# A change to a kernel

A Trainium2 kernel in raw Bass for eight cores. Each change is traced through the code before it is run; then its result is given, and at the end why.

## The inputs

From the reference program:

~~~python
D_MODEL = 2048
BATCH = 1
SEQ = 512
DEPTH = 1
MIX_WIDTH = D_MODEL
GLA_HEADS = 4
GLA_DV = MIX_WIDTH // 2 // GLA_HEADS
GLA_DK = GLA_DV // 2
GLA_RANK = 16
GLA_TAU = 16.0
GLA_CHUNK = 64
ATT_HEADS = 16
ATT_HD = (MIX_WIDTH - GLA_HEADS * GLA_DV) // ATT_HEADS
DILATED_PATTERNS = ((128, 1), (512, 4), (2048, 16))
PEER_NKEYS = 128
PEER_EXPERTS = PEER_NKEYS * PEER_NKEYS
PEER_HEADS = 8
PEER_TOPK = 16
PEER_DQ = 256
PEER_TOKEN_BLOCK = 64
EPS = 1e-6
NEG = -1e30
GLA_QK = GLA_HEADS * GLA_DK
GLA_V = GLA_HEADS * GLA_DV
ATT_W = ATT_HEADS * ATT_HD
IN_SPLITS = (GLA_QK, GLA_QK, GLA_V, GLA_V, GLA_RANK, GLA_RANK, ATT_W, ATT_W, ATT_W)
IN_WIDTH = sum(IN_SPLITS)
kernel_name = "hymba_gla_dilated_peer_encoder"
_drawn_inputs = setup_inputs
def setup_inputs(seed: int = 0) -> dict:
    key = jax.random.key(seed)
    ks = jax.random.split(key, 20)
    nrm = lambda k, shape, scale: jax.random.normal(k, shape, jnp.float32) * scale
    L = DEPTH
    return {
        "x": nrm(ks[0], (BATCH, SEQ, D_MODEL), 1.0),
        "norm1_g": 1.0 + nrm(ks[1], (L, D_MODEL), 0.02),
        "w_in": nrm(ks[2], (L, D_MODEL, IN_WIDTH), D_MODEL ** -0.5),
        "gla_gate_up_f": nrm(ks[3], (L, GLA_RANK, GLA_QK), GLA_RANK ** -0.5),
        "gla_gate_bias_f": nrm(ks[4], (L, GLA_QK), 0.1),
        "gla_gate_up_b": nrm(ks[5], (L, GLA_RANK, GLA_QK), GLA_RANK ** -0.5),
        "gla_gate_bias_b": nrm(ks[6], (L, GLA_QK), 0.1),
        "gla_norm_g": 1.0 + nrm(ks[7], (L, GLA_DV), 0.02),
        "att_norm_g": 1.0 + nrm(ks[8], (L, ATT_W), 0.02),
        "w_out": nrm(ks[9], (L, MIX_WIDTH, D_MODEL), MIX_WIDTH ** -0.5),
        "norm2_g": 1.0 + nrm(ks[10], (L, D_MODEL), 0.02),
        "peer_w_q": nrm(ks[11], (L, D_MODEL, PEER_HEADS * PEER_DQ), D_MODEL ** -0.5),
        "peer_sub_keys": nrm(ks[12], (L, PEER_HEADS, 2, PEER_NKEYS, PEER_DQ // 2), (PEER_DQ // 2) ** -0.5),
        "peer_u": nrm(ks[13], (L, PEER_EXPERTS, D_MODEL), D_MODEL ** -0.5),
        "peer_v": nrm(ks[14], (L, PEER_EXPERTS, D_MODEL), 0.5),
        "final_norm_g": 1.0 + nrm(ks[15], (D_MODEL,), 0.02),
    }
def setup_inputs(seed=0):
    import zlib
    import numpy as np
    out = dict(_drawn_inputs(seed))
    spreads = {}
    factors = {}
    for name, (base, spread) in spreads.items():
        noise = np.random.default_rng([zlib.crc32(name.encode()), seed]).standard_normal(out[name].shape)
        drawn = base * np.exp(spread * noise) if base else spread * noise
        out[name] = __import__('jax').numpy.asarray(drawn.astype(out[name].dtype))
    for name, factor in factors.items():
        out[name] = (out[name] * factor).astype(out[name].dtype)
    return out
~~~

## The kernel

This version passes the check below. Parts that the changes do not touch are left out, as marked.

~~~python
from contextlib import ExitStack
import concourse.bass as bass
import numpy as np
from concourse import mybir
F32 = mybir.dt.float32
F32R = mybir.dt.float32r
U32 = mybir.dt.uint32
ALU = mybir.AluOpType
ACT = mybir.ActivationFunctionType
AX = mybir.AxisListType
CORES = 8
P = 128
# ... lines 13 to 17 left out
D = 2048
# ... lines 19 to 21 left out
ATT_HEADS, HD = 16, 64
PAIRS = ATT_HEADS // 2
NKEYS, PEER_HEADS, TOPK = 128, 8, 16
# ... lines 25 to 28 left out
LOW = -3.0e38
BLOCK = 512
# ... lines 31 to 38 left out
def places(name):
    return tuple(m for m, n in enumerate(ORDER) if n == name)
M_AV, M_GV = (places("av0"), places("av1")), (places("gv0"), places("gv1"))
M_GATE, M_GK, M_AK, M_AB, M_XT = places("gate")[0], places("gk"), places("ak"), places("ab"), places("xt")
M_GQ, M_GR0, M_GR1, M_AQ0, M_AQ1 = OWN_JOBS = (places("gq"), places("gr0"), places("gr1"), places("aq0"), places("aq1"))
OWN_BANKS = (4, 5, 4, 5, 4)
HEAD_BANKS = (3, 0, 1, 2)
M_OG, M_OA, M_Q = places("og"), places("oa"), places("q")[0]
H_END = M_OA[-1]
SPLIT = sorted([M_GATE, *M_GK, *M_AK, *M_AB, *M_XT, *M_AV[0], *M_AV[1]])
# ... lines 49 to 54 stand in the diff
TURN_Q = (M_Q + LAST,) + tuple(min(M_Q + 4 * b + 4, NTILES - 1) for b in range(1, HEAD_BLOCKS))
KEY_Q = (M_Q + LAST,) + tuple(min(M_Q + 4 * b + 5, NTILES - 1) for b in range(1, HEAD_BLOCKS))
WARM_UP = 26
EARLY_DOTS = 4
EIGHT = TOPK // 2
ROUNDS = HEAD_BLOCKS * TOPK
H_BANKS, ATT_BANKS = (0, 1), (2, 3)
N2_BANKS = (6, 7, 0, 1)
GATHERS = [("u", r) for r in range(TOPK)]
for _r in range(ROUNDS - TOPK):
    GATHERS += [("v", _r), ("u", _r + TOPK)]
GATHERS += [("v", _r) for _r in range(ROUNDS - TOPK, ROUNDS)]
# ... lines 67 to 71 left out
C_COUNT = C_LATER + TT
# ... lines 73 to 75 left out
BLOCK_TOKENS = 2 * OWN
# ... lines 77 to 102 left out
RING = 9
# ... lines 104 to 111 left out
FREE_AFTER = {RING: M_AB[2], RING + 1: M_AB[2], RING + 2: M_AB[3], RING + 3: M_AB[3], PART_0: M_AB[0], PART_4: M_AB[0],
# ... lines 113 to 120 left out
def all_places():
    free, found = [(-1, p) for p in range(RING)] + [(m, p) for p, m in FREE_AFTER.items()], []
# ... lines 123 to 137 left out
class Chain:
    def __init__(self, eng, sem):
        self.eng, self.sem, self.n = eng, sem, 0
    def __call__(self, ins):
        self.after(self.mark(ins))
    def mark(self, ins):
        self.n += 1
        ins.then_inc(self.sem, 1)
        return self.n
    def after(self, n):
        self.eng.wait_ge(self.sem, n)
def layer(nc, x_t, x_tok, x_own, weights, gate_w, peer_u, peer_v, sub_keys, table, gate_up, gate_mask, gate_add, scan_mask, dist, count,
          gain_f, out):
    with ExitStack() as ctx:
        def sb(name, shape, dt=F32):
            return ctx.enter_context(nc.sbuf_tensor(name, shape, dt))
        def sem(name):
            return ctx.enter_context(nc.semaphore(name))
        psum = ctx.enter_context(nc.psum_tensor("psum", [P, 8, T], F32))
# ... lines 157 to 198 left out
        at = work[0:OWN, 5888:6144].rearrange("p (b d q) -> p b d q", b=2, d=2)
# ... lines 200 to 219 left out
        x_out, gain_f_t, gain_row = work[:, 0:1024], work[:, 1024:2048], work[0:1, 3072:5120]
# ... lines 221 to 227 left out
        tk_in, tk_cut = [tk(n).rearrange("p (c k) -> p c k", c=2) for n in (0, 1)]
        pair_sum, pair_cut = tk(2), tk(3)
        picked = tk(4, 512).rearrange("p (c a b) -> p c a b", a=TOPK, b=TOPK)
        tiny = tk(6).rearrange("p (n k) -> p n k", k=TOPK)
        val, idx, idx_f = tiny[:, 0:2], tiny[:, 2:4].bitcast(U32), tiny[:, 4:6]
        top, place, place_2, place_f = tiny[:, 6], tiny[:, 8].bitcast(U32), tiny[:, 9:11].bitcast(U32), tiny[:, 11:13]
        sel, expert_f = tiny[:, 13:15], tiny[:, 15]
        q_t = tk(7)
        experts = tk(8)[:, 0:ROUNDS].bitcast(U32)
        gates, dots, weight, gelu = [tk(8)[:, 64 * n:64 * n + 64] for n in (1, 2, 3)] + [tk(9)[:, 0:64]]
        top_exp = tk(9)[:, 64:64 + ROUNDS]
        count_up = const[:, C_COUNT:C_COUNT + TOPK]
        small = tk(9)[:, 192:208]
        ss, r2, tk_neg, tk_sum, tk_inv = small[:, 0:2], small[:, 4:5], small[:, 5:6], small[:, 6:7], small[:, 7:8]
        ss_f, r_f, unused_root = small[:, 8:10], small[:, 12:13], small[:, 13:14]
        s_raw = [sem(f"s_raw{n}") for n in range(SLOTS)]
        s_gather = [sem(f"s_gather{n}") for n in range(FIRST_ONCE)]
        s_first_hi, s_first_lo, s_gain_table = sem("s_first_hi"), sem("s_first_lo"), sem("s_gain_table")
        s_w_hi, s_w_lo, s_tile_done = sem("s_w_hi"), sem("s_w_lo"), sem("s_tile_done")
        s_table, s_gate_tables, s_att_tables, s_late_tables = [sem(n) for n in (
            "s_table", "s_gate_tables", "s_att_tables", "s_late_tables")]
        s_ones, s_act_hi, s_act_lo, s_own_x = sem("s_ones"), sem("s_act_hi"), sem("s_act_lo"), sem("s_own_x")
        s_x_square, s_x_added, s_r_sums, s_inverse, s_rms, s_r_twice = [sem(n) for n in (
            "s_x_square", "s_x_added", "s_r_sums", "s_inverse", "s_rms", "s_r_twice")]
        s_vector_step, s_scalar_step, s_pool_step = sem("s_vector_step"), sem("s_scalar_step"), sem("s_pool_step")
        s_rows_taken, s_turned, s_gq, s_gr, s_silu, s_aq_zero, s_aq = [sem(n) for n in (
            "s_rows_taken", "s_turned", "s_gq", "s_gr", "s_silu", "s_aq_zero", "s_aq")]
        s_gate_taken, s_ext, s_z, s_gate_log, s_la, s_cum, s_decay = [sem(n) for n in (
            "s_gate_taken", "s_ext", "s_z", "s_gate_log", "s_la", "s_cum", "s_decay")]
        s_v_rows, s_decayed, s_scores, s_at_copied, s_at_masked = [sem(n) for n in (
            "s_v_rows", "s_decayed", "s_scores", "s_at_copied", "s_at_masked")]
        s_weighed, s_mix, s_mix_hi, s_mix_lo, s_half_mixed, s_mixed = [sem(n) for n in (
            "s_weighed", "s_mix", "s_mix_hi", "s_mix_lo", "s_half_mixed", "s_mixed")]
        s_head_square, s_head_inverse, s_head_rms, s_gla_y = [sem(n) for n in (
            "s_head_square", "s_head_inverse", "s_head_rms", "s_gla_y")]
        s_ak_taken, s_logits, s_biased, s_max, s_probs, s_probs_turned, s_counted, s_prob_sum = [sem(n) for n in (
            "s_ak_taken", "s_logits", "s_biased", "s_max", "s_probs", "s_probs_turned", "s_counted", "s_prob_sum")]
        s_values, s_y_gained, s_y_att = sem("s_values"), sem("s_y_gained"), sem("s_y_att")
        s_att_square, s_att_sum, s_att_inverse, s_att_rms, s_att_out = [sem(n) for n in (
            "s_att_square", "s_att_sum", "s_att_inverse", "s_att_rms", "s_att_out")]
        s_residual, s_h_part, s_h_rows, s_h_turned, s_h_summed, s_h_gain, s_h_square, s_square_folded, s_n2_turned = [sem(n) for n in (
            "s_residual", "s_h_part", "s_h_rows", "s_h_turned", "s_h_summed", "s_h_gain", "s_h_square", "s_square_folded", "s_n2_turned")]
        s_n2_inverse, s_n2_rms, s_n2, s_q_rows, s_q_turned, s_q_t, s_key_scores, s_key_taken = [sem(n) for n in (
            "s_n2_inverse", "s_n2_rms", "s_n2", "s_q_rows", "s_q_turned", "s_q_t", "s_key_scores", "s_key_taken")]
# ... lines 272 to 279 stand in the diff
        def gathered(eng, g):
            n = FIRST_GATHER + g
            eng.wait_ge(s_gather[place_of(n)], 16 * uses(n))
        def buffer(n):
            p = place_of(n)
            if p >= FIRST_PART:
# ... lines 286 to 291 stand in the diff
                if n >= RING:
                    eng.wait_ge(s_tile_done, FREE_AFTER[place_of(n)] + 1)
            elif last < FIRST_GATHER:
# ... lines 295 to 300 left out
                elif m in SPLIT:
                    eng.wait_ge(s_w_lo, SPLIT.index(m))
                else:
                    eng.wait_ge(s_tile_done, m + 1)
            else:
                what, r = GATHERS[last - FIRST_GATHER]
                eng.wait_ge(s_dot if what == "u" else s_v_round, r + 1)
        @block.sync
        def _(sp):
            for n in range(FIRST_GATHER):
                place_free(sp, n)
# ... lines 312 to 314 left out
                elif m in M_XT:
                    src = x_tok[M_XT.index(m)]
                else:
                    src = gate_w if m == M_GATE else weights[m - sum(t < m for t in (M_GATE, *M_XT))]
# ... lines 319 to 327 stand in the diff
            link = Chain(pool, s_pool_step)
            pool.wait_ge(s_x_square, 2)
# ... lines 330 to 334 left out
            nc.gpsimd.tensor_tensor(own_x[:, :, :], act_hi[:, :, 0:OWN].bitcast(F32), act_lo[:, :, 0:OWN].bitcast(F32), ALU.add).then_inc(s_own_x, 1)
# ... lines 336 to 341 left out
            pool.wait_ge(s_mix_lo, HEADS)
            pool.dma_start(dist_t, dist).then_inc(s_att_tables, 16)
# ... lines 344 to 356 stand in the diff
            for g, (what, r) in enumerate(GATHERS):
# ... lines 358 to 363 stand in the diff
        def _(eng):
            link = Chain(eng, s_scalar_step)
            def split(m):
                n, w = turn_of(m), SPLIT.index(m)
# ... lines 368 to 370 left out
                nc.scalar.copy(w_hi[:, w % 2], buffer(n)).then_inc(s_w_hi, 1)
            def root(dst, inverted, count_of, done):
                eng.wait_ge(inverted, count_of)
                nc.scalar.activation(dst, dst, ACT.Sqrt).then_inc(done, 1)
# ... lines 375 to 382 left out
            def value_rows(b):
                eng.wait_ge(s_rms, 1)
                eng.wait_ge(s_tile_done, M_AV[b][-1] + 1)
                for s in range(AT):
                    nc.scalar.activation(vbuf[:, HALF_VALUES * b + BLOCK * s:HALF_VALUES * b + BLOCK * (s + 1)], psum[:, s], ACT.Copy, scale=r_tok[:, s:s + 1]).then_inc(s_v_rows, 1)
# ... lines 388 to 395 left out
            def gate_exps(h):
# ... lines 397 to 406 left out
                nc.scalar.activation(decay[:, n], decay[:, n], ACT.Exp, scale=1.0 / TAU).then_inc(s_decay, 1)
            def copy_at(h):
# ... lines 409 to 413 left out
                for b in range(2):
                    nc.scalar.activation(at[:, b], psum[0:OWN, HEAD_BANKS[h], HALF * b:HALF * b + P].rearrange("p (d q) -> p d q", q=OWN),
                                         ACT.Copy, scale=r_twice[0:OWN, 2 * b:2 * b + 1]).then_inc(s_at_copied, 1)
# ... lines 417 to 424 left out
            def head_rows(b):
                root(g_r[:, b:b + 1], s_head_inverse, b + 1, s_head_rms)
                eng.wait_ge(s_head_rms, b + 1)
                nc.scalar.activation(rows[:, 0:256], psum[:, bank_of(M_GV[b][0]), 0:DV], ACT.Copy, scale=g_r[:, b:b + 1]).then_inc(s_rows_taken, 1)
# ... lines 429 to 431 left out
            def top_exps(b):
                eng.wait_ge(s_top, b + 1)
                nc.scalar.activation(top_exp[:, TOPK * b:TOPK * (b + 1)], top, ACT.Exp, bias=tk_neg, scale=r2, accum_out=tk_sum).then_inc(s_top_exp, 1)
            def squares(i):
                if i:
                    eng.wait_ge(s_x_added, i)
                nc.scalar.activation(sq, buffer(turn_of_features(i)), ACT.Square).then_inc(s_x_square, 1)
            def features_hi(k):
                nc.scalar.activation(act_hi[:, k], buffer(turn_of_features(k // QUARTER))[:, BLOCK * (k % QUARTER):BLOCK * (k % QUARTER + 1)],
                                     ACT.Copy, scale=const[:, C_N1 + k:C_N1 + k + 1]).then_inc(s_act_hi, 1)
# ... lines 442 to 449 left out
            for i in range(QUARTER):
                c = slice(BLOCK * i, BLOCK * (i + 1))
                nc.scalar.copy(w_hi[:, 0, c], buffer(turn_of(0))[:, c]).then_inc(s_first_hi, 1)
# ... lines 453 to 509 left out
            split(M_AK[3])
# ... lines 511 to 515 left out
            for a in range(ALONE, PAIRS):
                exps(a)
            root(a_r, s_att_inverse, 1, s_att_rms)
            for i in range(2):
                eng.wait_ge(s_h_rows, i + 1)
                if i:
# ... lines 522 to 529 stand in the diff
                        eng.wait_ge(s_q_turned, b) if b else eng.wait_ge(s_turned, len(OWN_JOBS) + 2)
                        nc.scalar.copy(rows[:, :], psum[:, bank_of(M_Q + 4 * b)]).then_inc(s_q_rows, 1)
                        if 1 <= b < 3:
                            top_exps(b - 1)
                    if m == TURN_Q[b]:
                        eng.wait_ge(s_q_turned, b + 1)
                        if b:
# ... lines 537 to 542 stand in the diff
                            nc.scalar.activation(n2[:, BLOCK * j:BLOCK * (j + 1)], psum[:, N2_BANKS[j]], ACT.Copy, scale=r2).then_inc(s_n2, 1)
            for b in range(HEAD_BLOCKS):
                if b < 2:
                    top_exps(2 + b)
                c = slice(TOPK * b, TOPK * (b + 1))
                eng.wait_ge(s_dot, TOPK * (b + 1))
                nc.scalar.activation(gelu[:, c], dots[:, c], ACT.Gelu).then_inc(s_gelu, 1)
            for i in range(2):
                eng.wait_ge(s_gain_spread, i + 1)
                nc.scalar.copy(gain_f_t[:, BLOCK * i:BLOCK * (i + 1)], psum[:, 2 + i]).then_inc(s_gain_rows, 1)
            eng.wait_ge(s_n2_rms, 1)
            nc.scalar.activation(unused_root, r2, ACT.Sqrt)
            for i in range(2):
                eng.wait_ge(s_v_round, ROUNDS + i)
                if i:
# ... lines 558 to 563 stand in the diff
                return [w[:, SPLIT.index(m) % 2].rearrange("p (k c) -> p k c", c=columns) for w in (w_hi, w_lo)]
            def column_tile(m):
                hi, lo = parts(m, P)
# ... lines 567 to 582 left out
            def four_columns_tile(m, q):
                hi, lo = parts(m, BLOCK)
                for i in range(QUARTER):
                    between(m, i)
                    k = QUARTER * q + i
                    for j in (3, 0, 1, 2):
                        o, c = psum[:, AB_BANKS[j], 0:SEEN], slice(P * j, P * (j + 1))
                        if k == 0:
                            pe.wait_ge((s_biased, s_counted, s_y_att, s_ak_taken)[j], ALONE)
# ... lines 592 to 657 left out
            def before(m):
# ... lines 659 to 693 left out
                elif m in M_OA:
                    if m == M_OA[0]:
                        pe.wait_ge(s_ak_taken, 2)
                    pe.wait_ge(s_y_gained, M_OA.index(m) + 1)
                elif M_Q <= m < M_Q + QUARTER:
                    pe.wait_ge(s_h_gain, m - M_Q + 1)
                elif m > M_Q + 4 and (m - M_Q) % 4 == 0:
                    pe.wait_ge(s_q_rows, (m - M_Q) // 4 - 1)
            def between(m, k):
# ... lines 703 to 722 left out
                elif m == M_XT[2] and k == 2:
                    turn(3)
                elif m == M_AV[1][1] and k == 1:
# ... lines 726 to 744 stand in the diff
                elif m == M_OG[2]:
                    pair_a(3)
                elif m == M_OA[2]:
                    pair_b(3)
                elif m == M_OG[3]:
                    pair_c(3)
                elif m == M_OA[3]:
                    pair_a(4)
                elif m == M_OG[4]:
                    pair_a(5)
                elif m == M_OG[5]:
                    pair_b(4)
                    pair_a(6)
                elif m == M_OG[6]:
                    pair_c(4)
                    pair_b(5)
                    pair_a(7)
                elif m == M_OG[7]:
                    pair_c(5)
                    pair_b(6)
                elif m == M_OA[4]:
                    pair_c(6)
                    pair_b(7)
                elif m == M_OA[5]:
                    pair_c(7)
                elif m == M_OA[6]:
                    pe.wait_ge(s_att_square, 1)
                    for e in range(2):
                        last = nc.tensor.matmul(psum[OWN * e:OWN * (e + 1), 5, P:P + 1], att_sq, ones[:, 0:1], start=True, stop=True)
                    last.then_inc(s_att_sum, 1)
                elif m == H_END:
                    for i in range(2):
                        turn_h(i)
            def tile(m):
                if m in SPLIT[1:]:
                    pe.wait_ge(s_w_lo, SPLIT.index(m))
# ... lines 781 to 846 left out
            def pair_b(a):
                pe.wait_ge(s_probs, a + 1)
                if a == ALONE:
                    pe.wait_ge(s_ak_taken, ALONE + 2)
# ... lines 851 to 855 left out
            def pair_c(a):
                pe.wait_ge(s_counted, a + 1)
                if a == ALONE:
                    pe.wait_ge(s_ak_taken, ALONE + 3)
# ... lines 860 to 865 left out
                    return prob_t[a % 2][:, P * s + OWN * e:P * s + OWN * (e + 1)]
                halves = [slice(HD * e, HD * (e + 1)) for e in range(2)]
# ... lines 868 to 875 stand in the diff
                    for s in range(AT):
                        for e, half in enumerate(halves):
                            last = nc.tensor.matmul(psum[half, 5, OWN:2 * OWN], ones[:, 0:HD], probs(s, e), start=(s == 0), stop=(s == AT - 1))
                last.then_inc(s_values, 1)
            def turn_h(i):
                pe.wait_ge(s_h_rows, i + 1)
                for f in range(4):
                    c = BLOCK * i + P * f
                    last = nc.tensor.matmul(psum[:, 6 + i, P * f:P * (f + 1)], h_rows[:, c:c + P], idn, start=True, stop=True)
                last.then_inc(s_h_turned, 1)
            def sum_h(i):
                pe.wait_ge(s_n2, 3 + i)
                nc.tensor.matmul(psum[:, H_BANKS[i]], idn, h_rows[:, BLOCK * i:BLOCK * (i + 1)], start=True, stop=False).then_inc(s_h_summed, 1)
# ... lines 889 to 894 left out
            def across_halves(sums, done):
                for i in range(2):
                    last = nc.tensor.matmul(psum[:, 4, BLOCK - 1:BLOCK], fold, sums[:, i:i + 1], start=(i == 0), stop=(i == 1))
                last.then_inc(done, 1)
# ... lines 899 to 901 left out
            pe.wait_ge(s_ones, 1)
            keep_busy(WARM_UP)
# ... lines 904 to 918 stand in the diff
                        pe.wait_ge(s_q_t, b + 1)
                        pe.wait_ge(s_late_tables, 16)
                        if b:
                            pe.wait_ge(s_key_taken, b)
                        for e in range(2):
                            for c in range(2):
                                to = 256 * (b % 2) + NKEYS * c
                                last = nc.tensor.matmul(psum[OWN * e:OWN * (e + 1), 5, to:to + NKEYS],
# ... lines 927 to 932 stand in the diff
                if m == KEY_Q[1]:
                    for i in range(2):
                        sum_h(i)
            pe.wait_ge(s_gain_f, 16)
            pe.wait_ge(s_q_rows, HEAD_BLOCKS)
            for i in range(2):
                for e in range(2):
                    c = 2 * e + i
                    last = nc.tensor.matmul(psum[OWN * e:OWN * (e + 1), 2 + i], ones[0:1, 0:OWN], gain_row[:, BLOCK * c:BLOCK * (c + 1)], start=True, stop=True)
                last.then_inc(s_gain_spread, 1)
            for g, (what, r) in enumerate(GATHERS):
                if what != "v":
                    continue
# ... lines 946 to 954 stand in the diff
                                                start=False, stop=(r == ROUNDS - 1))
                    if i or r == ROUNDS - 1:
                        last.then_inc(s_v_round, 1)
            pe.wait_ge(s_x2_square, 2)
            across_halves(ss_f, s_x2_folded)
        @block.vector
        def _(dve):
            link = Chain(dve, s_vector_step)
            def rest(m):
                w = SPLIT.index(m)
                dve.wait_ge(s_w_hi, w)
                if m == M_GATE:
                    raw, hi = [v.rearrange("p (k c) -> p k c", c=P) for v in (buffer(turn_of(m)), w_hi[:, w % 2])]
                    for c in (16, 48):
                        last = nc.vector.tensor_tensor(hi[:, :, c:c + 16], raw[:, :, c:c + 16], hi[:, :, c:c + 16].bitcast(F32), ALU.subtract)
                        link.mark(last) if c == 16 else last.then_inc(s_w_lo, 1)
                    return
                nc.vector.tensor_tensor(w_lo[:, w % 2], buffer(turn_of(m)), w_hi[:, w % 2].bitcast(F32), ALU.subtract).then_inc(s_w_lo, 1)
            def inverse(ms, width, dst, done):
                link(nc.vector.tensor_scalar(dst, ms, 1.0 / width, EPS, ALU.mult, ALU.add))
                nc.vector.reciprocal(dst, dst).then_inc(done, 1)
# ... lines 976 to 1028 left out
            def mix_of(h):
                dve.wait_ge(s_at_masked, 4 * (h + 1))
                nc.vector.tensor_tensor(mix[0:OWN, 0:3:2], at[:, :, 0], at[:, :, 1], ALU.add).then_inc(s_mix, 1)
# ... lines 1032 to 1061 left out
            for i in range(QUARTER):
                dve.wait_ge(s_first_hi, i + 1)
                c = slice(BLOCK * i, BLOCK * (i + 1))
                nc.vector.tensor_tensor(w_lo[:, 0, c], buffer(turn_of(0))[:, c], w_hi[:, 0, c].bitcast(F32), ALU.subtract).then_inc(s_first_lo, 1)
            add_squares(0)
            for i in range(1, XT):
                rest(i)
                for k in range(QUARTER * i, QUARTER * (i + 1)):
                    features_lo(k)
# ... lines 1071 to 1109 stand in the diff
                dve.wait_ge(s_key_scores, b + 1)
# ... lines 1111 to 1133 stand in the diff
                dve.wait_ge(s_top_exp, b + 1)
                link(nc.vector.reciprocal(tk_inv, tk_sum))
                nc.vector.tensor_scalar(gates[:, c16], top_exp[:, c16], tk_inv, None, ALU.mult).then_inc(s_gates, 1)
# ... lines 1137 to 1155 left out
            def gla_out(b):
                dve.wait_ge(s_turned, len(OWN_JOBS) + b + 1)
                dve.wait_ge(s_silu, 1)
                for t in range(DVT):
# ... lines 1160 to 1163 left out
                    link.mark(last) if t == 0 else last.then_inc(s_gla_y, 1)
            def take_keys(a):
                if a < ALONE:
                    dve.wait_ge(s_tile_done, M_AK[a] + 1)
# ... lines 1168 to 1174 left out
            def bias(a):
# ... lines 1176 to 1180 left out
                nc.vector.scalar_tensor_tensor(out=prob[a % 2], in0=dist_t, scalar=const[:, C_SLOPE + a:C_SLOPE + a + 1], in1=psum[:, 6, 0:SEEN],
                                               op0=ALU.mult, op1=ALU.add).then_inc(s_biased, 1)
                dve.wait_ge(s_biased, a + 1)
                nc.vector.tensor_reduce(negmax[:, a % 2:a % 2 + 1], prob[a % 2], AX.X, ALU.max, negate=True).then_inc(s_max, 1)
            def count_probs(a):
                dve.wait_ge(s_probs_turned, a + 1)
                if a >= 2:
                    dve.wait_ge(s_values, a - 1)
                nc.vector.tensor_tensor(prob_t[a % 2].rearrange("p (s e q) -> p s e q", e=2, q=OWN),
                                        psum[:, 7, 0:SEEN].rearrange("p (s e q) -> p s e q", e=2, q=OWN),
                                        count_t.unsqueeze(2).broadcast_to([P, AT, 2, OWN]), ALU.mult).then_inc(s_counted, 1)
            def values(a):
                dve.wait_ge(s_values, a + 1)
# ... lines 1194 to 1202 left out
                else:
                    link(nc.vector.tensor_tensor(pair_sq, y_att[:, a], y_att[:, a], ALU.mult))
                    last = nc.vector.tensor_tensor(att_sq, att_sq, pair_sq, ALU.add)
                    link(last) if a < PAIRS - 1 else last.then_inc(s_att_square, 1)
# ... lines 1207 to 1225 left out
            nc.vector.tensor_tensor(ext, ext, gadd, ALU.add).then_inc(s_ext, 1)
# ... lines 1227 to 1314 left out
            for i in range(2):
                part = x_res[:, BLOCK * i:BLOCK * (i + 1)]
                nc.vector.tensor_tensor(part, psum[:, H_BANKS[i]], part, ALU.add).then_inc(s_h_part, 1)
            dve.wait_ge(s_att_sum, 1)
            inverse(psum[:, 5, P:P + 1], ATT_HEADS * HD, a_r, s_att_inverse)
            dve.wait_ge(s_att_rms, 1)
            dve.wait_ge(s_h_part, 2)
            for i in range(2):
                dve.wait_ge(s_tile_done, H_END + 1) if i else dve.wait_ge(s_att_out, 1)
                c = slice(BLOCK * i, BLOCK * (i + 1))
                nc.vector.scalar_tensor_tensor(out=h_rows[:, c], in0=psum[:, ATT_BANKS[i]], scalar=a_r, in1=x_res[:, c],
                                               op0=ALU.mult, op1=ALU.add).then_inc(s_h_rows, 1)
# ... lines 1327 to 1334 stand in the diff
            for b in range(HEAD_BLOCKS):
                if b == 1:
                    route(3)
                for g, (what, r) in enumerate(GATHERS):
                    if what == "u" and r // TOPK == b:
                        if r == EARLY_DOTS:
                            route(2)
                        gathered(dve, g)
                        row = buffer(FIRST_GATHER + g)
                        nc.vector.scalar_tensor_tensor(out=row, in0=row, scalar=1.0, in1=n2, op0=ALU.mult, op1=ALU.mult,
                                                       accum_out=dots[:, r:r + 1]).then_inc(s_dot, 1)
                c16 = slice(TOPK * b, TOPK * (b + 1))
                dve.wait_ge(s_gelu, b + 1)
                dve.wait_ge(s_gates, b + 1)
                link(nc.vector.tensor_tensor(weight[:, c16], gelu[:, c16], gates[:, c16], ALU.mult))
                if b >= 2:
# ... lines 1351 to 1364 stand in the diff
def quarter_tiles(w):
    n = w.shape[1] // BLOCK
    return w.reshape(4, QUARTER, P, n, BLOCK).transpose(3, 0, 2, 1, 4).reshape(n, 4, P, D)
def weight_tiles(a):
    w_in = a["w_in"][0]
    qk, vg, att = HEADS * DK, HEADS * DV, ATT_HEADS * HD
    at = np.cumsum([0, qk, qk, vg, vg, RANK, RANK, att, att, att])
    gq, gk, gv, gr, gf, gb, aq, ak, av = [w_in[:, at[n]:at[n + 1]] for n in range(9)]
    tiles = np.empty((NTILES, P, D), np.float32)
    tiles[list(M_GK)] = column_tiles(gk)
    tiles[list(M_AK)] = column_tiles(ak[:, :BLOCK])
    tiles[list(M_AB)] = quarter_tiles(ak[:, BLOCK:])[0]
# ... lines 1377 to 1383 left out
def core_tables(core, a):
    place, odd = core // 2, core % 2
# ... lines 1386 to 1388 left out
    before = start - 2 * np.arange(1, pairs_before + 1)
# ... lines 1390 to 1398 left out
    earlier, after = local < start, local >= start + BLOCK_TOKENS
# ... lines 1400 to 1404 left out
    at = 2 * HEADS * DK + 2 * HEADS * DV
# ... lines 1406 to 1472 left out
~~~

## The check

Each version is built for the chip and then run in the instruction-level simulator with its race detector on. The run must end, and the outputs must be finite and agree with the reference within bounds. A version can fail by a data race, a semaphore race, a deadlock, NaN or inf, wrong values, a read of memory that it has not written, or a refusal by the build. The simulator fills memory that was never written with NaN and refuses most reads of bytes that still belong to an earlier tile.

## Change 1, to the kernel above

~~~diff
--- before.py
+++ after.py
@@ -49,6 +49,7 @@
 LOADS = ([("x", 0), ("w", 0)] + [(what, i) for i in range(1, XT) for what in ("w", "x")]
          + [("w", m) for m in range(XT, NTILES)])
 ALONE = len(M_AK)
+POOL_SUMS = (0, 3, 5, 6)
 AB_BANKS = (6, 7, 5, 4)
 HEAD_BLOCKS = PEER_HEADS // 2
 K_ORDER = (0, 2, 1, 3)
@@ -272,8 +273,9 @@
         s_apart, s_top, s_top_exp, s_experts, s_gates = [sem(n) for n in (
             "s_apart", "s_top", "s_top_exp", "s_experts", "s_gates")]
         s_dot, s_gelu, s_spread, s_v_round = [sem(n) for n in ("s_dot", "s_gelu", "s_spread", "s_v_round")]
-        s_x2_square, s_x2_folded, s_f_inverse, s_f_rms, s_final, s_gain_f, s_gain_spread, s_gain_rows, s_out = [sem(n) for n in (
-            "s_x2_square", "s_x2_folded", "s_f_inverse", "s_f_rms", "s_final", "s_gain_f", "s_gain_spread", "s_gain_rows", "s_out")]
+        s_last_v = [sem(f"s_last_v{i}") for i in range(2)]
+        s_x2_square, s_x2_folded, s_f_inverse, s_f_rms, s_final, s_final_2, s_gained, s_gain_f, s_gain_spread, s_gain_rows, s_out = [sem(n) for n in (
+            "s_x2_square", "s_x2_folded", "s_f_inverse", "s_f_rms", "s_final", "s_final_2", "s_gained", "s_gain_f", "s_gain_spread", "s_gain_rows", "s_out")]
         block = ctx.enter_context(nc.Block())
         def landed(eng, n):
             eng.wait_ge(s_raw[place_of(n)], 16 * uses(n))
@@ -286,6 +288,8 @@
                 part = (*PARTS, *ONCE_PARTS)[p - FIRST_PART]
                 return late[:, D * part:D * (part + 1)]
             return ring[:, p] if p < RING else ring_more[:, FREED[p - RING]]
+        def by_bank(v):
+            return v.rearrange("p (e i c) -> p e i c", e=2, c=BLOCK)
         def place_free(eng, n):
             last = load_before(n)
             if last is None:
@@ -319,9 +323,8 @@
                 sp.dma_start(buffer(n), src).then_inc(s_raw[place_of(n)], 16)
             sp.wait_ge(s_tile_done, NTILES)
             sp.dma_start(gain_row, gain_f).then_inc(s_gain_f, 16)
-            for i in range(2):
-                sp.wait_ge(s_final, i + 1)
-                sp.dma_start(out[:, BLOCK * i:BLOCK * (i + 1)], x_out[:, BLOCK * i:BLOCK * (i + 1)]).then_inc(s_out, 16)
+            sp.wait_ge(s_final, 1)
+            sp.dma_start(out[:, 0:BLOCK], x_out[:, 0:BLOCK]).then_inc(s_out, 16)
             sp.wait_ge(s_out, 32)
         @block.gpsimd
         def _(pool):
@@ -344,13 +347,13 @@
             pool.dma_start(work[:, 2560:2560 + AT * OWN], count).then_inc(s_att_tables, 16)
             pool.wait_ge(s_tile_done, M_GV[1][-1] + 1)
             pool.dma_start(x_res, x_own).then_inc(s_residual, 16)
-            for a in range(PAIRS - 1):
-                if a == ALONE:
+            for n, a in enumerate(POOL_SUMS):
+                if n == 2:
                     pool.wait_ge(s_tile_done, M_AB[2] + 1)
                     pool.dma_start(late[:, 4096:6144], sub_keys).then_inc(s_late_tables, 16)
                 pool.wait_ge(s_counted, a + 1)
-                if a:
-                    pool.wait_ge(s_values, a)
+                if n:
+                    pool.wait_ge(s_values, POOL_SUMS[n - 1] + 1)
                 p = prob_t[a % 2]
                 link(nc.gpsimd.tensor_tensor(prob_sum, p[:, 0:P], p[:, P:2 * P], ALU.add))
                 nc.gpsimd.tensor_tensor(prob_sum, prob_sum, p[:, 2 * P:3 * P], ALU.add).then_inc(s_prob_sum, 1)
@@ -358,6 +361,11 @@
                 n = FIRST_GATHER + g
                 pool.wait_ge(s_experts, r // EIGHT + 1)
                 place_free(pool, n)
+                if g == len(GATHERS) - 1:
+                    for i in range(2):
+                        pool.indirect_dma_start(by_bank(buffer(n))[:, :, i], None, by_bank(peer_v)[:, :, i],
+                                                bass.IndirectOffsetOnAxis(experts[:, r:r + 1], 0)).then_inc(s_last_v[i], 16)
+                    break
                 pool.indirect_dma_start(buffer(n), None, peer_u if what == "u" else peer_v,
                                         bass.IndirectOffsetOnAxis(experts[:, r:r + 1], 0)).then_inc(s_gather[place_of(n)], 16)
         @block.scalar
@@ -522,8 +530,6 @@
                     eng.wait_ge(s_h_square, i)
                 nc.scalar.activation(junk, h_rows[:, BLOCK * i:BLOCK * (i + 1)], ACT.Square, accum_out=ss[:, i:i + 1]).then_inc(s_h_square, 1)
             for m in range(M_Q, NTILES):
-                if m == M_Q + 1:
-                    root(r2, s_n2_inverse, 1, s_n2_rms)
                 for b in range(HEAD_BLOCKS):
                     if m == M_Q + 4 * b + LAST:
                         eng.wait_ge(s_tile_done, m + 1)
@@ -537,6 +543,7 @@
                             eng.wait_ge(s_key_scores, b)
                         nc.scalar.copy(q_t, psum[:, 4, 0:256]).then_inc(s_q_t, 1)
                     if m == KEY_Q[b] and b == 0:
+                        root(r2, s_n2_inverse, 1, s_n2_rms)
                         eng.wait_ge(s_n2_rms, 1)
                         for j in range(4):
                             eng.wait_ge(s_n2_turned, j + 1)
@@ -558,6 +565,11 @@
                     eng.wait_ge(s_x2_square, i)
                 nc.scalar.activation(junk, psum[:, H_BANKS[i]], ACT.Square, accum_out=ss_f[:, i:i + 1]).then_inc(s_x2_square, 1)
             root(r_f, s_f_inverse, 1, s_f_rms)
+            eng.wait_ge(s_f_rms, 1)
+            eng.wait_ge(s_gained, 2)
+            nc.scalar.activation(x_out[:, BLOCK:2 * BLOCK], x_out[:, BLOCK:2 * BLOCK], ACT.Copy, scale=r_f).then_inc(s_final_2, 1)
+            eng.wait_ge(s_final_2, 1)
+            eng.dma_start(out[:, BLOCK:2 * BLOCK], x_out[:, BLOCK:2 * BLOCK]).then_inc(s_out, 16)
         @block.tensor
         def _(pe):
             def parts(m, columns):
@@ -726,19 +738,19 @@
                     turn(4)
                 elif m == M_AV[1][3] and k == 2:
                     turn_heads(0)
-                elif m == M_AK[1] and k == 5:
+                elif m == M_AK[1] and k == 7:
                     turn_heads(1)
                 for a in range(ALONE - 1):
                     if m == M_AK[a + 1] and k == 2 and a:
                         pair_a(a)
-                    if m == M_AK[a + 1] and k == (7 if a else 3):
+                    if m == M_AK[a + 1] and k == (7 if a else 5):
                         pair_b(a)
-                    if m == M_AK[a + 1] and k == (14 if a else 10):
+                    if m == M_AK[a + 1] and k == (14 if a else 12):
                         pair_c(a)
             def after(m):
                 if m == M_GQ[1]:
                     z(1)
-                elif m == M_AQ0[1]:
+                elif m == M_GR1[3]:
                     scores(3)
                 elif m == M_GV[1][2]:
                     pair_a(0)
@@ -868,8 +880,8 @@
                 for s in range(AT):
                     for e, half in enumerate(halves):
                         nc.tensor.matmul(psum[half, 5, 0:OWN], av[:, a // 4, s, a % 4, half], probs(s, e), start=(s == 0), stop=(s == AT - 1))
-                if a < PAIRS - 1:
-                    pe.wait_ge(s_prob_sum, a + 1)
+                if a in POOL_SUMS:
+                    pe.wait_ge(s_prob_sum, POOL_SUMS.index(a) + 1)
                     for e, half in enumerate(halves):
                         last = nc.tensor.matmul(psum[half, 5, OWN:2 * OWN], ones[:, 0:HD], prob_sum[:, OWN * e:OWN * (e + 1)], start=True, stop=True)
                 else:
@@ -904,15 +916,12 @@
             for m in range(NTILES):
                 tile(m)
                 after(m)
-                if m == M_Q + 1:
-                    pe.wait_ge(s_h_square, 2)
-                    across_halves(ss, s_square_folded)
                 for b in range(HEAD_BLOCKS):
                     if m == TURN_Q[b]:
                         pe.wait_ge(s_q_rows, b + 1)
                         if b:
                             pe.wait_ge(s_q_t, b)
-                        else:
+                        if b == 1:
                             pe.wait_ge(s_n2_inverse, 1)
                         folded(psum[:, 4]).then_inc(s_q_turned, 1)
                     if m == KEY_Q[b]:
@@ -927,6 +936,9 @@
                                                         q_t[:, OWN * (2 * e + c):OWN * (2 * e + c + 1)], keys[:, 2 * (2 * b + e) + c],
                                                         start=True, stop=True)
                         last.then_inc(s_key_scores, 1)
+                        if b == 0:
+                            pe.wait_ge(s_h_square, 2)
+                            across_halves(ss, s_square_folded)
                 if m == KEY_Q[0] + 1:
                     for j in range(4):
                         turn_n2(j)
@@ -946,9 +958,12 @@
                 b, k = divmod(r, TOPK)
                 if k == 0:
                     pe.wait_ge(s_spread, b + 1)
-                gathered(pe, g)
+                if r < ROUNDS - 1:
+                    gathered(pe, g)
                 v_rows = buffer(FIRST_GATHER + g)
                 for i in range(2):
+                    if r == ROUNDS - 1:
+                        pe.wait_ge(s_last_v[i], 16)
                     for e in range(2):
                         c = 2 * e + i
                         last = nc.tensor.matmul(psum[OWN * e:OWN * (e + 1), H_BANKS[i]], spread[:, b % 2, k], v_rows[:, BLOCK * c:BLOCK * (c + 1)],
@@ -1071,39 +1086,40 @@
                 add_squares(i)
             def apart():
                 dve.sem_inc(s_apart, 1)
-            def sixteen(*searches):
+            def best_eight(searches):
                 found = []
                 for values, cut, best, where in searches:
                     apart()
-                    found.append(link.mark(nc.vector.max(best[:, 0:8], values)))
-                removed = []
+                    found.append(link.mark(nc.vector.max(best[:, 0:EIGHT], values)))
                 for (values, cut, best, where), n in zip(searches, found):
                     link.after(n)
                     apart()
-                    removed.append(link.mark(nc.vector.match_replace(cut, best[:, 0:8], values, LOW)))
+                    last = link.mark(nc.vector.max_index(where[:, 0:EIGHT], best[:, 0:EIGHT], values))
+                link.after(last)
+            def next_eight(searches):
+                removed, found = [], []
                 for values, cut, best, where in searches:
                     apart()
-                    link.mark(nc.vector.max_index(where[:, 0:8], best[:, 0:8], values))
-                found = []
+                    removed.append(link.mark(nc.vector.match_replace(cut, best[:, 0:EIGHT], values, LOW)))
                 for (values, cut, best, where), n in zip(searches, removed):
                     link.after(n)
                     apart()
-                    found.append(link.mark(nc.vector.max(best[:, 8:16], cut)))
+                    found.append(link.mark(nc.vector.max(best[:, EIGHT:TOPK], cut)))
                 for (values, cut, best, where), n in zip(searches, found):
                     link.after(n)
                     apart()
-                    last = link.mark(nc.vector.max_index(where[:, 8:16], best[:, 8:16], cut))
+                    last = link.mark(nc.vector.max_index(where[:, EIGHT:TOPK], best[:, EIGHT:TOPK], cut))
                 link.after(last)
             def expert_ids(b, c):
-                c8 = slice(EIGHT * c, EIGHT * (c + 1))
-                link.mark(nc.vector.tensor_single_scalar(place_2[:, 0, c8], place[:, c8], 4, ALU.logical_shift_right))
-                link(nc.vector.tensor_single_scalar(place_2[:, 1, c8], place[:, c8], TOPK - 1, ALU.bitwise_and))
+                c8, n = slice(EIGHT * c, EIGHT * (c + 1)), EIGHT * (c + 1)
+                link.mark(nc.vector.tensor_single_scalar(place_2[:, 0, c8], place[:, c8], 3 + c, ALU.logical_shift_right))
+                link(nc.vector.tensor_single_scalar(place_2[:, 1, c8], place[:, c8], n - 1, ALU.bitwise_and))
                 link(nc.vector.tensor_copy(place_f[:, :, c8], place_2[:, :, c8]))
-                by_place = [P, 2, EIGHT, TOPK]
-                link(nc.vector.tensor_tensor(picked[:, :, c8], place_f[:, :, c8].unsqueeze(3).broadcast_to(by_place),
-                                             count_up.unsqueeze(1).unsqueeze(1).broadcast_to(by_place), ALU.is_equal))
-                link(nc.vector.tensor_tensor(picked[:, :, c8], picked[:, :, c8], idx_f.unsqueeze(2).broadcast_to(by_place), ALU.mult))
-                link(nc.vector.tensor_reduce(sel[:, :, c8], picked[:, :, c8], AX.X, ALU.add))
+                by_place = [P, 2, EIGHT, n]
+                link(nc.vector.tensor_tensor(picked[:, :, c8, 0:n], place_f[:, :, c8].unsqueeze(3).broadcast_to(by_place),
+                                             count_up[:, 0:n].unsqueeze(1).unsqueeze(1).broadcast_to(by_place), ALU.is_equal))
+                link(nc.vector.tensor_tensor(picked[:, :, c8, 0:n], picked[:, :, c8, 0:n], idx_f[:, :, 0:n].unsqueeze(2).broadcast_to(by_place), ALU.mult))
+                link(nc.vector.tensor_reduce(sel[:, :, c8], picked[:, :, c8, 0:n], AX.X, ALU.add))
                 link(nc.vector.scalar_tensor_tensor(out=expert_f[:, c8], in0=sel[:, 0, c8], scalar=float(NKEYS), in1=sel[:, 1, c8], op0=ALU.mult, op1=ALU.add))
                 nc.vector.tensor_copy(experts[:, TOPK * b + EIGHT * c:TOPK * b + EIGHT * (c + 1)], expert_f[:, c8]).then_inc(s_experts, 1)
             def route(b):
@@ -1111,23 +1127,33 @@
                 c16 = slice(TOPK * b, TOPK * (b + 1))
                 nc.vector.tensor_copy(tk_in.rearrange("p c k -> p (c k)"), psum[:, 5, 256 * (b % 2):256 * (b % 2) + 256]).then_inc(s_key_taken, 1)
                 dve.wait_ge(s_key_taken, b + 1)
-                sixteen(*((tk_in[:, c], tk_cut[:, c], val[:, c], idx[:, c]) for c in range(2)))
+                searches = [(tk_in[:, c], tk_cut[:, c], val[:, c], idx[:, c]) for c in range(2)]
+                best_eight(searches)
+                link.mark(nc.vector.tensor_copy(idx_f[:, :, 0:EIGHT], idx[:, :, 0:EIGHT]))
+                few = pair_cut[:, 0:EIGHT * EIGHT]
+                link(nc.vector.tensor_tensor(few.rearrange("p (a b) -> p a b", b=EIGHT), val[:, 0, 0:EIGHT].unsqueeze(2).broadcast_to([P, EIGHT, EIGHT]),
+                                             val[:, 1, 0:EIGHT].unsqueeze(1).broadcast_to([P, EIGHT, EIGHT]), ALU.add))
+                if b:
+                    dve.wait_ge(s_top_exp, b)
+                apart()
+                link(nc.vector.max(top[:, 0:EIGHT], few))
+                apart()
+                link(nc.vector.max_index(place[:, 0:EIGHT], top[:, 0:EIGHT], few))
+                expert_ids(b, 0)
+                if b == 0:
+                    dve.wait_ge(s_square_folded, 1)
+                    inverse(psum[:, 4, BLOCK - 1:BLOCK], D, r2, s_n2_inverse)
+                next_eight(searches)
+                link.mark(nc.vector.tensor_copy(idx_f[:, :, EIGHT:TOPK], idx[:, :, EIGHT:TOPK]))
                 link(nc.vector.tensor_tensor(pair_sum.rearrange("p (a b) -> p a b", b=TOPK), val[:, 0].unsqueeze(2).broadcast_to([P, TOPK, TOPK]),
                                              val[:, 1].unsqueeze(1).broadcast_to([P, TOPK, TOPK]), ALU.add))
-                if b:
-                    dve.wait_ge(s_top_exp, b)
-                link.mark(nc.vector.tensor_copy(idx_f, idx))
-                for c in range(2):
-                    values = pair_cut if c else pair_sum
-                    c8 = slice(EIGHT * c, EIGHT * (c + 1))
-                    if c:
-                        apart()
-                        link(nc.vector.match_replace(pair_cut, top[:, 0:EIGHT], pair_sum, LOW))
-                    apart()
-                    link(nc.vector.max(top[:, c8], values))
-                    apart()
-                    link(nc.vector.max_index(place[:, c8], top[:, c8], values))
-                    expert_ids(b, c)
+                apart()
+                link(nc.vector.match_replace(pair_cut, top[:, 0:EIGHT], pair_sum, LOW))
+                apart()
+                link(nc.vector.max(top[:, EIGHT:TOPK], pair_cut))
+                apart()
+                link(nc.vector.max_index(place[:, EIGHT:TOPK], top[:, EIGHT:TOPK], pair_cut))
+                expert_ids(b, 1)
                 if b == 0:
                     dve.wait_ge(s_n2_rms, 1)
                 nc.vector.tensor_scalar(tk_neg, top[:, 0:1], -1.0, r2, ALU.mult, ALU.mult).then_inc(s_top, 1)
@@ -1327,8 +1353,6 @@
             for i in range(2):
                 for e in range(2):
                     gained_h(i, e)
-            dve.wait_ge(s_square_folded, 1)
-            inverse(psum[:, 4, BLOCK - 1:BLOCK], D, r2, s_n2_inverse)
             for b in range(2):
                 route(b)
             dve.wait_ge(s_n2, 4)
@@ -1351,14 +1375,16 @@
                     dve.wait_ge(s_v_round, TOPK * (b - 1))
                 nc.vector.tensor_tensor(spread[:, b % 2], fold[:, 0:OWN].unsqueeze(1).broadcast_to([P, TOPK, OWN]),
                                         across(weight[:, c16], OWN), ALU.mult).then_inc(s_spread, 1)
+            dve.wait_ge(s_gain_rows, 2)
+            for i in range(2):
+                c = slice(BLOCK * i, BLOCK * (i + 1))
+                dve.wait_ge(s_v_round, ROUNDS + i)
+                nc.vector.tensor_tensor(x_out[:, c], psum[:, H_BANKS[i]], gain_f_t[:, c], ALU.mult).then_inc(s_gained, 1)
             dve.wait_ge(s_x2_folded, 1)
             inverse(psum[:, 4, BLOCK - 1:BLOCK], D, r_f, s_f_inverse)
             dve.wait_ge(s_f_rms, 1)
-            dve.wait_ge(s_gain_rows, 2)
-            for i in range(2):
-                c = slice(BLOCK * i, BLOCK * (i + 1))
-                nc.vector.scalar_tensor_tensor(out=x_out[:, c], in0=psum[:, H_BANKS[i]], scalar=r_f, in1=gain_f_t[:, c],
-                                               op0=ALU.mult, op1=ALU.mult).then_inc(s_final, 1)
+            dve.wait_ge(s_gained, 1)
+            nc.vector.tensor_scalar(x_out[:, 0:BLOCK], x_out[:, 0:BLOCK], r_f, None, ALU.mult).then_inc(s_final, 1)
 def column_tiles(w):
     n = w.shape[1] // P
     return w.reshape(KD, P, n, P).transpose(2, 1, 0, 3).reshape(n, P, D)
~~~

### Trace

1. The hunks, in order.
- `POOL_SUMS = (0, 3, 5, 6)`: the pairs whose probability sum Pool makes.
- New semaphores `s_last_v[0..1]`, `s_final_2`, `s_gained`; new helper `by_bank`, a view `p e i c`.
- SP: stores only `out[:, 0:BLOCK]`, still waits `s_out` 32.
- Pool: the pair-sum loop runs over `POOL_SUMS`; the last gather becomes two half gathers.
- Scalar: `root(r2, ...)` moves from `M_Q + 1` to `KEY_Q[0]`; at the end it scales and stores half 1 of `x_out`.
- PE: positions of `turn_heads(1)`, `pair_b(0)`, `pair_c(0)` and `scores(3)`; `pair_c` uses `POOL_SUMS`; `across_halves(ss, ...)` moves after the key scores of b = 0; the last round waits on `s_last_v[i]`.
- Vector: `sixteen` is split in two, with an 8 by 8 first search in `few = pair_cut[:, 0:64]`; the inverse of `r2` moves into `route(0)`; the gain multiply comes before the inverse of `r_f`.

2. Pair sums. Pool trips are a = 0, 3, 5, 6. It waits `s_counted` 1, 4, 6, 7 and, from n = 1, `s_values` 1, 4, 6. PE waits `s_prob_sum` 1, 2, 3, 4 for those pairs. Can `prob_sum` be overwritten too early? The wait `s_values, POOL_SUMS[n - 1] + 1` follows PE's last read of it. Can `prob_t[a % 2]` be rewritten under Pool? `count_probs(a)` waits `s_values` a - 1, so `pair_c(a - 2)` is over, and for a pool pair that followed Pool's sum. Pairs 1, 2, 4 take the branch that pair 7 already took, into bank 5 columns `OWN:2*OWN`, after the first groups have had their last matmul. The `sub_keys` load moves from a = 4 to a = 5, and PE still waits `s_late_tables` 16 before the keys. No cycle appears here.

3. Moved PE pieces. At `M_AK[1]` the order was `pair_b(0)` 3, `turn_heads(1)` 5, `pair_c(0)` 10; it is now 5, 7, 12, the same order. `scores(3)` moves to `M_GR1[3]`; `ORDER` and the body of `scores` are left out, so its new neighbours cannot be followed. No other branch of `after` shown tests `M_GR1[3]`, so nothing is shadowed.

4. The `r2` path. `TURN_Q[0]` and `KEY_Q[0]` are both `M_Q + LAST`. PE waits `s_q_rows` 1, folds into bank 4, waits `s_q_t` 1, writes the key scores, waits `s_h_square` 2, then writes bank 4 column 511. Is Scalar still reading bank 4? `pe.wait_ge(s_q_t, b + 1)` closes that. Vector in `route(0)` needs `s_key_scores` 1, then `s_square_folded` 1, and increments `s_n2_inverse`; Scalar's `root` follows, then `s_n2_rms`, which `route(0)` awaits only after its inverse. Scalar's earlier squares need none of this, so no cycle forms. Before bank 4 is next folded into, `if b == 1: pe.wait_ge(s_n2_inverse, 1)` covers Vector's read. The q tiles' banks are not printed in full; the wait `s_q_rows, HEAD_BLOCKS` before gains go to banks 2 and 3 suggests those two.

5. Routing arithmetic. Can the best eight sums use an index above 7? A pair at sorted places (a, b) has at least (a + 1)(b + 1) - 1 pairs not below it, so with a ≥ 8 eight others precede it. An 8 by 8 table suffices. Its position is 8a + b: shift `3 + c` = 3, mask `n - 1` = 7; for c = 1 shift 4, mask 15 on `pair_sum`. The two tables add the same operands, so `match_replace` finds equal values.

6. Orders inside `route`. `idx_f[:, :, 0:8]` is marked before the linked sum, so `expert_ids(b, 0)` reads finished bytes. With n = 8 only `idx_f[..., 0:8]` and `picked[..., 0:8]` are read, all written. `few` is read by linked `max` and `max_index` before `match_replace` rewrites `pair_cut`. `top` is rewritten after `s_top_exp` b. The broadcasts give [P, 2, 8, n] on both sides. This part holds.

7. The last gather. r = 63: the two destinations are columns `e*1024 + i*512 + c`, and PE's `c = 2 * e + i` blocks match them. PE waits `s_last_v[0]` before bank 0 and `s_last_v[1]` before bank 1. `s_v_round` reaches 64 after i = 0 and 65 after i = 1. The source `by_bank(peer_v)[:, :, i]` starts at column 512 for i = 1, with 1024 elements per row inside a row step of 2048. Whether the builder takes the index scale from the row step, and keeps that start, is not visible, and the Trainium skill does not say; this is a risk but not a finding.

8. The tail in SBUF. Vector writes `x_out` half 1 and increments `s_gained` to 2; Scalar waits `s_f_rms` 1 and `s_gained` 2, scales in place, waits `s_final_2`, then stores. Vector waits its own `s_gained` 1 before scaling half 0. Two stores of 16 meet only the wait of 32. Where `junk` lies is left out, so whether it meets `x_out` cannot be judged.

9. The tail in PSUM. The old Vector code read `psum[:, H_BANKS[i]]` after `s_x2_folded` 1, hence after PE's `s_x2_square` 2 and both Scalar squares. That wait no longer precedes the read. The new code is `dve.wait_ge(s_v_round, ROUNDS + i)` and then `tensor_tensor(x_out[:, c], psum[:, H_BANKS[i]], gain_f_t[:, c], ALU.mult)`.

10. Scalar in the same stretch waits `s_v_round, ROUNDS + i` and runs `activation(junk, psum[:, H_BANKS[i]], ACT.Square, ...)`. For i = 0 both wake at 64, and both read bank 0 over all 128 partitions and 512 columns. Does another wait part them? Vector's `s_gain_rows` 2 comes from copies that Scalar made before it, and Scalar's `s_x2_square` wait stands only before i = 1 and names its own work. Nothing orders the two reads. For i = 1 on bank 1 it is the same at 65.

11. Are two reads harmless? The Trainium skill's PSUM page counts any two engines on one bank × quadrant as a collision, Scalar read against Vector read included, with wrong data for the readers. The bytes themselves are not written then: PE is finished with bank 0 and works on bank 1. So a detector that looks only for a write would not see it, while one that follows the bank rule would.

12. Weighing. Steps 2, 4, 5 and 6 close on the lines quoted. Two places stay open: the offset source of the split gather, and the unordered Scalar and Vector reads of banks 0 and 1. The second follows from printed lines, since both engines are released by the same increment. The forecast is a PSUM bank conflict at the gain multiply, with real doubt over whether two reads are counted by the detector.

Verdict before the run: it fails with a data race (chance of passing: 46 in 100).

### Result

The version was refused by the build.

~~~text
AssertionError: indirect_dma_start: the indexed AP [[2048, 16384], [1024, 2], [1, 512]] (in_ when in_offset is given, out when out_offset is given) must be contiguous. The chip reads each indexed row at base + index * (product of the sizes after the offset axis) and ignores the AP's strides. Index a contiguous view instead, for example flatten the tensor and multiply the indices by the real row stride.
  line 1492, in kernel: layer(nc, *args, out)
  line 329, in layer: @block.gpsimd
  line 366, in _: pool.indirect_dma_start(by_bank(buffer(n))[:, :, i], None, by_bank(peer_v)[:, :, i],
~~~

## Trying a fix

Step 7 left this place open. The message rejects in_, `by_bank(peer_v)[:, :, i]`, whose AP is [[2048, 16384], [1024, 2], [1, 512]]: 16384 rows of stride 2048 that hold two runs of 512, 1024 apart. The chip multiplies the index by the product of the sizes after the offset axis, 2 * 512 = 1024, and ignores the strides. The split gather of the change therefore cannot address its rows. The unsplit gathers use contiguous rows of 2048. A repair needs a contiguous source and indices in its units. Seen as rows of 512, `peer_v` has block c = 2 * e + i of expert x at row 4x + c. Four index columns, made before the last `s_experts` increment, let each bank be filled by two gathers, so PE must wait for 32. Columns 2, 3, 10 and 11 of `small` carry no printed name, and `small` holds `ss_f` and `r_f` to the end. No other printed gather has a split source.

~~~diff
--- before.py
+++ after.py
@@ -242,4 +242,5 @@
         ss, r2, tk_neg, tk_sum, tk_inv = small[:, 0:2], small[:, 4:5], small[:, 5:6], small[:, 6:7], small[:, 7:8]
         ss_f, r_f, unused_root = small[:, 8:10], small[:, 12:13], small[:, 13:14]
+        last_rows = [small[:, n:n + 1].bitcast(U32) for n in (2, 3, 10, 11)]
         s_raw = [sem(f"s_raw{n}") for n in range(SLOTS)]
         s_gather = [sem(f"s_gather{n}") for n in range(FIRST_ONCE)]
@@ -289,6 +290,4 @@
                 return late[:, D * part:D * (part + 1)]
             return ring[:, p] if p < RING else ring_more[:, FREED[p - RING]]
-        def by_bank(v):
-            return v.rearrange("p (e i c) -> p e i c", e=2, c=BLOCK)
         def place_free(eng, n):
             last = load_before(n)
@@ -363,7 +362,10 @@
                 place_free(pool, n)
                 if g == len(GATHERS) - 1:
+                    v_blocks = peer_v.rearrange("r (q c) -> (r q) c", c=BLOCK)
                     for i in range(2):
-                        pool.indirect_dma_start(by_bank(buffer(n))[:, :, i], None, by_bank(peer_v)[:, :, i],
-                                                bass.IndirectOffsetOnAxis(experts[:, r:r + 1], 0)).then_inc(s_last_v[i], 16)
+                        for e in range(2):
+                            c = 2 * e + i
+                            pool.indirect_dma_start(buffer(n)[:, BLOCK * c:BLOCK * (c + 1)], None, v_blocks,
+                                                    bass.IndirectOffsetOnAxis(last_rows[c], 0)).then_inc(s_last_v[i], 16)
                     break
                 pool.indirect_dma_start(buffer(n), None, peer_u if what == "u" else peer_v,
@@ -964,5 +966,5 @@
                 for i in range(2):
                     if r == ROUNDS - 1:
-                        pe.wait_ge(s_last_v[i], 16)
+                        pe.wait_ge(s_last_v[i], 32)
                     for e in range(2):
                         c = 2 * e + i
@@ -1122,4 +1124,7 @@
                 link(nc.vector.tensor_reduce(sel[:, :, c8], picked[:, :, c8, 0:n], AX.X, ALU.add))
                 link(nc.vector.scalar_tensor_tensor(out=expert_f[:, c8], in0=sel[:, 0, c8], scalar=float(NKEYS), in1=sel[:, 1, c8], op0=ALU.mult, op1=ALU.add))
+                if b == HEAD_BLOCKS - 1 and c == 1:
+                    for q in range(4):
+                        link(nc.vector.tensor_scalar(last_rows[q], expert_f[:, TOPK - 1:TOPK], 4.0, float(q), ALU.mult, ALU.add))
                 nc.vector.tensor_copy(experts[:, TOPK * b + EIGHT * c:TOPK * b + EIGHT * (c + 1)], expert_f[:, c8]).then_inc(s_experts, 1)
             def route(b):
~~~

The source is now 65536 contiguous rows of 512, and the largest index is 4 * 16383 + 3 = 65535, exact in fp32. The linked index writes precede the eighth `s_experts` increment, for which Pool waits at r = 63. Each `s_last_v[i]` reaches 32. New risks are the row count of 65536 and a left-out use of the four columns. The unordered Scalar and Vector reads of steps 9 and 10 remain and could still be reported. Passing is somewhat more likely than not. Chance of passing: 69 in 100.

The patched version failed with a data race.

~~~text
PsumBankConflict: PSUM bank conflict (core 0): Activation READ(psum) and the earlier DVE READ(psum) both use PSUM bank 0, partitions 0-31, and nothing orders them: the earlier instruction is DVE instruction #515 and engine Activation is only synchronized with DVE instructions through #514. Two engines may not access one 2048-byte PSUM bank within the same 32-partition quadrant at the same time, reads included and whether or not their bytes overlap (here partitions 0-127 on DVE and 0-127 on Activation): the bank is one single-ported RAM per partition and the hardware does not arbitrate. On trn2 the NEFF runs to completion and NRT reports TRAINIUM_NC_ERROR_TYPE_PSUM_COLLISION (NRT_EXEC_COMPLETED_WITH_ERR, code 1004), a colliding read can return corrupted data and a colliding Activation or DVE write is mostly dropped; measured for every pairing of a PE write, an Activation read or write and a DVE read or write in one block, clean across quadrants and across banks. Order the two with a semaphore wait, or put them on different banks. (neuron-cc's scheduler fences such pairs, in a pass con
~~~

### A second try, on top of the first

The split-gather refusal is gone, and the fault it hid, the one of steps 9 and 10, now shows. The printed part of the message, which is cut at its end, names bank 0: a DVE read, instruction #515, and an Activation read, with Activation synchronized only through DVE #514. These are the gain multiply into `x_out` and `ACT.Square` into `junk`, both released by `s_v_round` 64. At 65 the same pair meets on bank 1. The change set this off by moving the multiply ahead of `s_x2_folded`, which had implied both squares. This repair puts each multiply after the square on its bank. `s_x2_square` 2 does so for both banks. A wait of i + 1 would order the banks too, but would let square 1 write `junk`, whose place is left out, beside the first `x_out` write.

~~~diff
--- before.py
+++ after.py
@@ -1384,5 +1384,5 @@
             for i in range(2):
                 c = slice(BLOCK * i, BLOCK * (i + 1))
-                dve.wait_ge(s_v_round, ROUNDS + i)
+                dve.wait_ge(s_x2_square, 2)
                 nc.vector.tensor_tensor(x_out[:, c], psum[:, H_BANKS[i]], gain_f_t[:, c], ALU.mult).then_inc(s_gained, 1)
             dve.wait_ge(s_x2_folded, 1)
~~~

Scalar raises `s_x2_square` to 2 only after both squares, each behind its `s_v_round` count, so both multiplies follow the last PE writes and every Scalar read of banks 0 and 1. Scalar waits for `s_gained` 2 only after the squares, so no cycle forms. The gain multiply still precedes the inverse of `r_f`. What remains is a later hidden fault, such as the in-place scaling and the two stores, which look ordered. Chance of passing: 88 in 100.

The patched version passed the check.

The check confirms both repairs together: the indices 4x + c fetch the right rows, and the two reads of each bank are ordered. The patched version was not run on a chip. It cures the fault but orders more than the banks need: `s_x2_square` at i + 1 would part them, and waiting for 2 gives up Vector's multiply on bank 0 beside Scalar's square on bank 1. The worry over `junk` guesses at a left-out line.

## Why change 1 failed

Two rules decide the case. The first is the build's: the indexed source of an indirect DMA must be contiguous, because its strides are ignored. The other gathers index `peer_u` or `peer_v` whole, 2048 elements per row and a step of 2048, and so did the last one before the change.

The second fault has its own rule, stated by the conflict report and by the Trainium skill's page on PSUM: two engines may not use one bank and quadrant at the same time, and two reads count. Before the change Vector read banks 0 and 1 only after `s_x2_folded`, which PE raises after both of Scalar's squares.

The first cannot reach a chip, since the build stops at it. The second would have reached one as soon as the gather was mended.

On a chip. The build refuses this version, so no program exists and nothing reaches a chip.

The trace in hindsight. Step 7 reached the line of the refusal. It gave 1024 elements per row inside a row step of 2048, then called the index scale "a risk but not a finding". It did not test the source for contiguity, although the printed slice has a gap between its two runs, a shape that no other printed gather has. The shape alone could raise a strong suspicion.

Step 12 then ranked a simulator conflict first, although a refusal by the build comes before any simulation. So the verdict was right that the version fails and wrong about how.

Steps 9 and 10 hold: the second run reported the pair of reads they describe. That run also settles the doubt of steps 11 and 12, for this detector follows the bank rule and counts two reads.

To carry over. When a change slices the table of an indirect DMA, compare the product of the sizes after the offset axis with the row step of the indexed view; if they differ, or the view has gaps, this builder refuses it. When a change moves a PSUM read ahead of a wait, find which other engine's accesses to that bank the wait had kept apart, reads included.
